# A change to a kernel

A Trainium2 kernel in Tile. Each change is traced through the code before it is run; then its result is given, and at the end why.

## The inputs

From the reference program:

~~~python
D_MODEL = 1024
BATCH = 1
SEQ = 1024
DEPTH = 1
CHUNK = 64
PLE_DIM = 256
HEAD_DIM = 64
SWA_HEADS = 8
SWA_KV_HEADS = 2
SWA_GROUP = SWA_HEADS // SWA_KV_HEADS
WINDOW = 128
SWA_BLOCK = WINDOW
FOX_HEADS = 8
FOX_BLOCK = 128
D_FF = 4 * D_MODEL
N_BRANCH = 2
RMS_EPS = 1e-6
SWA_Q = SWA_HEADS * HEAD_DIM
SWA_KV = SWA_KV_HEADS * HEAD_DIM
FOX_W = FOX_HEADS * HEAD_DIM
GATE_W = N_BRANCH * D_MODEL
SPLIT_POINTS = tuple(np.cumsum([SWA_Q, SWA_KV, SWA_KV, FOX_W, FOX_W, FOX_W, FOX_HEADS]).tolist())
D_IN = SPLIT_POINTS[-1] + GATE_W
N_MIXERS = 2
N_POOL_LAYERS = (DEPTH + N_MIXERS - 1) // N_MIXERS
N_GLA_LAYERS = DEPTH // N_MIXERS
POOL_WIDTH = D_MODEL
POOL_WINDOWS = (2, 4, 8, 16)
POOL_GROUPS = len(POOL_WINDOWS)
POOL_GROUP_DIM = POOL_WIDTH // POOL_GROUPS
GLA_HEADS = 4
GLA_KEY_WIDTH = D_MODEL // 2
GLA_VALUE_WIDTH = D_MODEL
GLA_HEAD_K = GLA_KEY_WIDTH // GLA_HEADS
GLA_HEAD_V = GLA_VALUE_WIDTH // GLA_HEADS
GLA_GATE_RANK = 16
GLA_GATE_NORMALIZER = 16.0
def setup_inputs(seed=0):
    out = dict(first_inputs(seed))
    for name, value in second_inputs(seed + 1).items():
        if name != "x":
            out[name + "_2"] = value
    return out
def setup_inputs(seed=0):
    import zlib
    import numpy as np
    out = dict(_drawn_inputs(seed))
    spreads = {}
    factors = {'g_mix': 7.282,
     'swa_sinks': 8.0,
     'g_mlp': 3.03,
     'g_ple': 8.0,
     'norm_w_2': 4.33,
     'pool_group_b_2': 5.348,
     'final_norm_w_2': 2.831}
    for name, (base, spread) in spreads.items():
        noise = np.random.default_rng([zlib.crc32(name.encode()), seed]).standard_normal(out[name].shape)
        drawn = base * np.exp(spread * noise) if base else spread * noise
        out[name] = __import__('jax').numpy.asarray(drawn.astype(out[name].dtype))
    for name, factor in factors.items():
        out[name] = (out[name] * factor).astype(out[name].dtype)
    return out
~~~

## The kernel

This version passes the check below. Parts that the changes do not touch are left out, as marked.

~~~python
from contextlib import ExitStack
from itertools import chain
import numpy as np
import concourse.bass as bass
import concourse.tile as tile
from concourse import mybir
from concourse._compat import with_exitstack
F32 = mybir.dt.float32
F32R = mybir.dt.float32r
ACTF = mybir.ActivationFunctionType
ALU = mybir.AluOpType
P = 128
S = 1024
D = 1024
KT = D // P
NH = S // 512
HD = 64
HEADS = 8
DFF = 4096
CH = 4
NCHUNK = DFF // (CH * P)
EPS = 1e-6
BIG = 3.0e38
PAGES = 44
NT2 = 12
IN_ORDER = [("s", 2), ("s", 3)]
for _p, _n in enumerate((2, 3, 3, 3, 5)):
    _g = sum(k == "g" for k, _ in IN_ORDER)
    IN_ORDER += [("g", _g + i) for i in range(_n)]
    IN_ORDER += [("v", _p), ("q", _p), ("k", _p)] if _p < 4 else []
class Pending:
    def __init__(self):
        self.seqs = []
    def defer(self, *steps):
        self.seqs.append(list(steps))
    def tick(self):
        for seq in list(self.seqs):
            seq.pop(0)()
            if not seq:
                self.seqs.remove(seq)
    def flush(self):
        while self.seqs:
            self.tick()
@with_exitstack
def block_kernel(ctx: ExitStack, tc: tile.TileContext, a: dict):
    nc = tc.nc
    pg = ctx.enter_context(tc.tile_pool(name="pg", bufs=PAGES))
    t2p = ctx.enter_context(tc.tile_pool(name="t2p", bufs=NT2))
    cst = ctx.enter_context(tc.tile_pool(name="cst", bufs=1))
    sm = ctx.enter_context(tc.tile_pool(name="sm", bufs=8))
    dmp = ctx.enter_context(tc.tile_pool(name="dmp", bufs=2))
    psp = ctx.enter_context(tc.tile_pool(name="psp", bufs=8, space=bass.MemoryType.PSUM))
    drm = ctx.enter_context(tc.tile_pool(name="drm", bufs=1, space=bass.MemoryType.DRAM))
    ctx.enter_context(tc.manual_schedule())
    uid = [0]
    def nop():
        pass
    def nm(s):
        uid[0] += 1
        return f"{s}_{uid[0]}"
    def page(dt=F32, name="pg"):
        return pg.tile([P, 1024], dt, tag="pg", name=nm(name))
    def half(dt=F32, name="t2"):
        return t2p.tile([P, 512], dt, tag="t2", name=nm(name))
    def bank(name="ps"):
        return psp.tile([P, 512], F32, tag="ps", name=nm(name))
    def small(n, name="sm"):
        return sm.tile([P, n], F32, tag=f"sm{n}", name=nm(name))
    def f32(ap):
        return ap.bitcast(F32)
    V, A, G, T = nc.vector, nc.scalar, nc.gpsimd, nc.tensor
    pend = Pending()
    defer, tick = pend.defer, pend.tick
    def mm(out, lhsT, rhs, start, stop):
        T.matmul(out, lhsT=lhsT, rhs=rhs, start=start, stop=stop)
    def load(out, in_):
        nc.sync.dma_start(out=out, in_=in_)
    def store(out, in_):
        defer(nop, nop, nop, lambda: nc.sync.dma_start(out=out, in_=in_))
    def const(name, shape):
        t = cst.tile(shape, F32, name=name)
        load(t, a[name])
        return t
    units = []
    def add_units(name, n):
        first = len(units)
        for i in range(n):
            units.append(a[name][i])
        return list(range(first, first + n))
    U_first = add_units("w_first", 4)
    U_in = add_units("w_in", 30)
    U_plep = add_units("w_plep", 2)
    U_bra = add_units("w_bra", 4)
    U_brb = add_units("w_brb", 4)
    U_mix = add_units("w_mix", 8)
    U_ff1, U_ff2 = [], []
    for c in range(NCHUNK):
        for i in range(CH):
            U_ff1.append(len(units))
            units.append(a["w_ff1"][c * CH + i])
        for i in range(CH):
            U_ff2.append(len(units))
            units.append(a["w_ff2"][c * CH + i])
    U_pleg = add_units("w_pleg", 8)
    U_pin, U_grp = [], []
    for i in range(16):
        U_pin.append(len(units))
        units.append(a["w_pin"][i])
        if i in (3, 11):
            U_grp.append(len(units))
            units.append(a["w_grp"][len(U_grp) - 1])
    U_pout = add_units("w_pout", 8)
    raw, hi_t, lo_t = {}, {}, {}
    ptr = {"dma": 0, "split": 0}
    pool_share = {"n": 0}
    fast = U_first + U_ff2[:CH] + U_pin[:3] + U_grp
    def w_dma(i):
        while ptr["dma"] <= min(i, len(units) - 1):
            j = ptr["dma"]
            raw[j] = page(F32, "wr")
            load(raw[j], units[j])
            ptr["dma"] += 1
    def w_lo(j):
        pool_share["n"] += 1
        eng = V if pool_share["n"] % 3 == 0 or j in fast else G
        eng.tensor_tensor(out=lo_t[j], in0=raw.pop(j), in1=f32(hi_t[j]), op=ALU.subtract)
    def w_split(j, now=False):
        hi_t[j] = page(F32R, "wh")
        lo_t[j] = page(F32R, "wl")
        def s_hi():
            A.copy(out=hi_t[j], in_=raw[j])
        def s_lo():
            w_lo(j)
        if now:
            s_hi()
            s_lo()
        else:
            defer(s_hi, s_lo)
    def w_ahead(split_to, dma_to, now=False):
        w_dma(max(dma_to, split_to))
        while ptr["split"] <= min(split_to, len(units) - 1):
            w_split(ptr["split"], now)
            ptr["split"] += 1
    def w_need(i):
        w_ahead(i, i, now=True)
        while i in raw:
            tick()
        return hi_t[i], lo_t[i]
    def w_drop(i):
        del hi_t[i], lo_t[i]
    mhalf = cst.tile([P, 1], F32, name="mhalf")
    G.memset(mhalf, -0.5)
    A.activation(out=small(1, "warm"), in_=mhalf, func=ACTF.Square)
    gmix = const("g_mix", [P, KT])
    xT, uh, ul = {}, {}, {}
    def prep_x(k):
        uh[k], ul[k] = page(F32R, "uh"), page(F32R, "ul")
        for c in ([slice(0, 512), slice(512, 1024)] if k == 0 else [slice(0, 1024)]):
            A.activation(out=uh[k][:, c], in_=xT[k][:, c], func=ACTF.Identity, scale=gmix[:, k:k + 1])
            V.scalar_tensor_tensor(out=ul[k][:, c], in0=xT[k][:, c], scalar=gmix[:, k:k + 1], in1=f32(uh[k][:, c]),
                                   op0=ALU.mult, op1=ALU.subtract)
    def sq_x(k):
        A.activation(out=xT[k], in_=xT[k], func=ACTF.Square)
        if k:
            V.tensor_tensor(out=xT[0], in0=xT[0], in1=xT[k], op=ALU.add)
            del xT[k]
    raw[0], xT[0] = page(F32, "wr"), page(F32, "xT")
    ptr["dma"] = 1
    for t, src in ((xT[0], a["xT"][0]), (raw[0], units[0])):
        load(t[:, 0:512], src[:, 0:512])
    load(xT[0][:, 512:1024], a["xT"][0][:, 512:1024])
    load(raw[0][:, 512:1024], units[0][:, 512:1024])
    for k in range(1, KT):
        if k % 2 == 0:
            w_dma(k // 2)
        xT[k] = page(F32, "xT")
        load(xT[k], a["xT"][k])
    ident = const("ident", [P, P])
    tri = const("tri", [P, P])
    ones = cst.tile([P, P], F32, name="ones")
    G.memset(ones, 1.0)
    wf_raw = half(F32, "wfr")
    load(wf_raw[:, 0:64], a["w_f"])
    wf = page(F32R, "wf")
    wfv = wf.rearrange("p (k c) -> p k c", k=KT)
    def prep_forget():
        G.memset(f32(wf), 0.0)
        rv = wf_raw[:, 0:64].rearrange("p (k c) -> p k c", k=KT)
        A.copy(out=wfv[:, :, 0:8], in_=rv)
        V.tensor_tensor(out=wfv[:, :, 8:16], in0=rv, in1=f32(wfv[:, :, 0:8]), op=ALU.subtract)
    bfor = const("b_forget", [P, HEADS])
    sink = const("sinks", [P, HEADS])
    cmask = const("cmask", [P, P])
    poolb = const("pool_b", [P, KT])
    pools = const("pool_s", [P, KT])
    rcnt = const("rcnt", [P, 64])
    def rsqrt_mean(ss, r=None):
        n = ss.shape[1]
        t = small(n, "rt")
        V.tensor_scalar(out=t, in0=ss, scalar1=1.0 / D, scalar2=EPS, op0=ALU.mult, op1=ALU.add)
        r = small(n, "rr") if r is None else r
        G.tensor_tensor(out=r, in0=t, in1=mhalf.to_broadcast([P, n]), op=ALU.pow)
        return r
    grp_ps = [[bank("g0") for _ in range(2)] for _ in range(3)]
    def first_cols(k, m):
        c = slice((k % 2) * 512 + m * P, (k % 2) * 512 + (m + 1) * P)
        return hi_t[k // 2][:, c], lo_t[k // 2][:, c]
    r_b = page(F32, "r_b")
    r1 = cst.tile([P, KT], F32, name="r1")
    def root_x():
        ps = bank("ss")
        for t in range(KT):
            mm(ps[:, t:t + 1], xT[0][:, t * P:(t + 1) * P], ones[:, 0:1], True, True)
        rsqrt_mean(ps[:, 0:KT], r1)
        xT.clear()
    def spread(r, dst, hf):
        ps = bank("rb")
        for j in range(4):
            t = hf * 4 + j
            T.matmul(ps[:, j * P:(j + 1) * P], lhsT=r[:, t:t + 1].to_broadcast([P, P]), rhs=ident, start=True, stop=True)
        V.tensor_copy(out=dst[:, hf * 512:(hf + 1) * 512], in_=ps)
    hi_t[0], lo_t[0] = page(F32R, "wh"), page(F32R, "wl")
    ptr["split"] = 1
    V.tensor_copy(out=hi_t[0][:, 0:512], in_=raw[0][:, 0:512])
    prep_x(0)
    V.tensor_tensor(out=lo_t[0][:, 0:512], in0=raw[0][:, 0:512], in1=f32(hi_t[0][:, 0:512]), op=ALU.subtract)
    A.copy(out=hi_t[0][:, 512:1024], in_=raw[0][:, 512:1024])
    V.tensor_tensor(out=lo_t[0][:, 512:1024], in0=raw[0][:, 512:1024], in1=f32(hi_t[0][:, 512:1024]), op=ALU.subtract)
    del raw[0]
    w_dma(1)
    for k in range(KT):
        if k + 1 < KT:
            if k % 2 == 1:
                w_ahead(k // 2 + 1, k // 2 + 2, now=True)
            prep_x(k + 1)
        sq_x(k)
        for m in range(3):
            lh, ll = first_cols(k, m)
            for h in range(2):
                mm(grp_ps[m][h], lh, uh[k][:, h * 512:(h + 1) * 512], k == 0, False)
            for h in range(2):
                mm(grp_ps[m][h], lh, ul[k][:, h * 512:(h + 1) * 512], False, False)
            for h in range(2):
                mm(grp_ps[m][h], ll, uh[k][:, h * 512:(h + 1) * 512], False, k == KT - 1)
            if k == KT - 1 and m == 0:
                root_x()
        if k == 5:
            prep_forget()
    spread(r1, r_b, 0)
    spread(r1, r_b, 1)
    def act_pairs(h):
        return [(uh[k][:, h * 512:(h + 1) * 512], ul[k][:, h * 512:(h + 1) * 512]) for k in range(KT)]
    def ws_half(ps, wts, acts):
        n = len(wts)
        for k in range(n):
            (wh, wl), (xh, xl) = wts[k], acts[k]
            mm(ps, wh, xh, k == 0, False)
            mm(ps, wh, xl, False, False)
            mm(ps, wl, xh, False, k == n - 1)
            yield 0.65
    def ws_both(ps, wts, acts):
        n = len(wts)
        for k in range(n):
            wh, wl = wts[k]
            for h in range(2):
                mm(ps[h], wh, acts[h][k][0], k == 0, False)
            for h in range(2):
                mm(ps[h], wh, acts[h][k][1], False, False)
            for h in range(2):
                mm(ps[h], wl, acts[h][k][0], False, k == n - 1)
            yield 1.3
    def drive(gen):
        for _ in gen:
            tick()
    def w_cols(u, nk=KT, c=P):
        hv = hi_t[u].rearrange("p (k c) -> p k c", k=nk)
        lv = lo_t[u].rearrange("p (k c) -> p k c", k=nk)
        return lambda m: [(hv[:, k, m * P:(m + 1) * P], lv[:, k, m * P:(m + 1) * P]) for k in range(nk)]
    def as_rows(ps, acts, wts):
        n = len(acts)
        for k in range(n):
            (xh, xl), (wh, wl) = acts[k], wts[k]
            for f in range(2):
                mm(ps[f], xh, wh[:, f * 512:(f + 1) * 512], k == 0, False)
            for f in range(2):
                mm(ps[f], xh, wl[:, f * 512:(f + 1) * 512], False, False)
            for f in range(2):
                mm(ps[f], xl, wh[:, f * 512:(f + 1) * 512], False, k == n - 1)
            yield 1.3
    def split_page(src, n=1, name="sp"):
        h, l = page(F32R, name + "h"), page(F32R, name + "l")
        A.copy(out=h, in_=src)
        V.tensor_tensor(out=l, in0=src, in1=f32(h), op=ALU.subtract)
        return h, l
    HS = [slice(0, 64), slice(64, 128)]
    def evac_qk(ps, hf, scale, tiles):
        t = half(F32, "qk")
        c = slice(hf * 512, (hf + 1) * 512)
        V.scalar_tensor_tensor(out=t, in0=ps, scalar=scale, in1=r_b[:, c], op0=ALU.mult, op1=ALU.mult)
        def s_hi():
            for hd in range(2):
                A.copy(out=tiles[hd][HS[hd], c], in_=t[HS[hd]])
        def s_lo():
            for hd in range(2):
                V.tensor_tensor(out=tiles[hd][HS[1 - hd], c], in0=t[HS[hd]],
                                in1=f32(tiles[hd][HS[hd], c]), op=ALU.subtract)
        return s_hi, s_lo
    def evac_q(ps, hf, tiles):
        defer(*evac_qk(ps, hf, -(HD ** -0.5), tiles))
    def evac_k(ps, hf, X, Y):
        s_hi, s_lo = evac_qk(ps, hf, 1.0, X)
        c = slice(hf * 512, (hf + 1) * 512)
        def s_swap():
            for hd in range(2):
                for i in range(2):
                    nc.sync.dma_start(out=f32(Y[hd][HS[i], c]), in_=f32(X[hd][HS[1 - i], c]))
        defer(s_hi, s_lo, s_swap)
    def evac_v(ps, hf):
        t = half(F32, "vT")
        c = slice(hf * 512, (hf + 1) * 512)
        V.tensor_tensor(out=t, in0=ps, in1=r_b[:, c], op=ALU.mult)
        return t
    def v_turn(t, Vp):
        ps = bank("vt")
        for j in range(4):
            T.transpose(ps[:, j * P:(j + 1) * P], t[:, j * P:(j + 1) * P], ident)
        dst = Vp.rearrange("p (n c) -> p n c", c=P)
        src = ps.rearrange("p (n d) -> p n d", d=HD)
        def s_hi():
            A.copy(out=dst[:, :, 0:HD], in_=src)
        def s_lo():
            V.tensor_tensor(out=dst[:, :, HD:P], in0=src, in1=f32(dst[:, :, 0:HD]), op=ALU.subtract)
        defer(s_hi, s_lo)
# ... lines 334 to 339 left out
    def ev_first():
        for h in range(2):
            evac_k(grp_ps[0][h], h, swa["X"], swa["Y"])
        yield 0.0
        swaQ[0] = [page(F32R, "qS") for _ in range(2)]
        for h in range(2):
            evac_q(grp_ps[2][h], h, swaQ[0])
            yield 0.0
        for h in range(2):
            vts.append(evac_v(grp_ps[1][h], h))
            yield 0.0
        grp_ps.clear()
    done = set()
    c_dram = drm.tile([HEADS, S], F32, name="c_dram")
    oa_dram = drm.tile([4, P, 1024], F32, name="oa_dram")
    ob_dram = drm.tile([4, P, 1024], F32, name="ob_dram")
    def rest(n):
        for _ in range(n):
            yield 0.0
    def gen_forget():
# ... lines 360 to 404 left out
        yield 0.0
        V.scalar_tensor_tensor(out=L, in0=y, scalar=0.0, in1=q, op0=ALU.min, op1=ALU.subtract)
        yield 0.0
        yield from rest(8)
        ps = bank("cs")
        T.matmul(ps[:, 0:64], lhsT=tri, rhs=L, start=True, stop=False)
        for t in range(KT - 1):
            n = KT - 1 - t
            T.matmul(ps[:, (t + 1) * 8:64].rearrange("p (n h) -> p n h", n=n), lhsT=ones,
                     rhs=L[:, t * 8:(t + 1) * 8].unsqueeze(1).to_broadcast([P, n, HEADS]), start=False, stop=t == KT - 2)
        cc = half(F32, "cc")[:, 0:64]
        V.tensor_copy(out=cc.rearrange("p (h t) -> p h t", h=HEADS), in_=ps[:, 0:64].rearrange("p (t h) -> p h t", h=HEADS))
        yield from rest(4)
        ps = bank("ct")
        T.transpose(ps[0:64, 0:P], cc, ident)
        ct = half(F32, "ct")
        V.tensor_copy(out=ct[0:64, 0:P], in_=ps[0:64, 0:P])
        nc.sync.dma_start(out=c_dram.rearrange("h (t s) -> (h t) s", t=KT), in_=ct[0:64, 0:P])
        yield 0.1
    def gen_proj(u, evac):
        i = None if u is None else U_in[IN_ORDER.index(u)]
        if i is not None:
            w_need(i)
            w_ahead(i, i + 2)
            wts = w_cols(i)(0)
        else:
            wts = [first_cols(k, 3) for k in range(KT)]
            w_ahead(U_in[0], U_in[0] + 1)
        for hf in range(2):
            ps = bank("pj")
            for n, c in enumerate(ws_half(ps, wts, act_pairs(hf))):
                if n == 4 and i is not None and (hf == 0 or i == U_in[-1]):
                    w_ahead(i + 1 + hf, i + 2 + hf)
                yield c
            evac(ps, hf)
        if i is not None:
            w_drop(i)
        else:
            for j in U_first:
                w_drop(j)
    pair = {}
    def gen_pair(p):
        d = pair[p] = {}
        d["V"] = [page(F32R, "vF") for _ in range(2)]
        vt = {}
        def ev_v(ps, hf):
            vt[hf] = evac_v(ps, hf)
        yield from gen_proj(("v", p), ev_v)
        d["Q"] = [page(F32R, "qF") for _ in range(2)]
        n = 0
        for c in gen_proj(("q", p), lambda ps, hf: evac_q(ps, hf, d["Q"])):
            yield c
            n += 1
            if n in (2, 4):
                v_turn(vt[n // 2 - 1], d["V"][n // 2 - 1])
                yield 0.45
        d["X"] = [page(F32R, "kX") for _ in range(2)]
        d["Y"] = [page(F32R, "kY") for _ in range(2)]
        yield from gen_proj(("k", p), lambda ps, hf: evac_k(ps, hf, d["X"], d["Y"]))
    def gen_q(t):
        swaQ[t] = [page(F32R, "qS") for _ in range(2)]
        yield from gen_proj(("s", t) if t > 1 else None, lambda ps, hf: evac_q(ps, hf, swaQ[t]))
    def gen_start():
        side = chain(ev_first(), gen_forget())
        for c in chain(gen_q(1), gen_q(2), gen_q(3), gen_gate(0), gen_gate(1)):
            yield c
            yield next(side, 0.0)
        yield from side
    gate_dram = drm.tile([16, P, S], F32, name="gate_dram")
    def gen_gate(n):
        t = page(F32, "gate")
        def ev(ps, hf):
            c = slice(hf * 512, (hf + 1) * 512)
            V.tensor_tensor(out=t[:, c], in0=ps, in1=r_b[:, c], op=ALU.mult)
            if hf:
                store(gate_dram[n], t)
        yield from gen_proj(("g", n), ev)
    pp_dram = drm.tile([KT, P, D], F32, name="pp_dram")
    pT = []
    def gen_pT(split):
        for k in range(2):
            if split:
                pT[k] = split_page(pT[k], name="pT")
            else:
                pT.append(page(F32, "pT"))
                load(pT[k], a["pT"][k])
            yield 0.0
    oas = {}
    oar = {}
    def fetch_oa(i):
        oar[i] = page(F32, "oar")
        load(oar[i], oa_dram[i])
    def split_oa(i):
        u, hf = divmod(i, 2)
        oas[hf, u] = split_page(oar.pop(i), name="oa")
    def gen_ple():
        acts = pT
        for i in U_plep:
            w_need(i)
        w_ahead(U_plep[-1], U_bra[1])
        wts = [(hi_t[i], lo_t[i]) for i in U_plep]
        for t in range(KT):
            c = slice(t * P, (t + 1) * P)
            if t < 4:
                fetch_oa(t)
            ps = [bank("pp") for _ in range(2)]
            yield from as_rows(ps, [(h_[:, c], l_[:, c]) for h_, l_ in acts], wts)
            o = page(F32, "pp")
            A.copy(out=o[:, 0:512], in_=ps[0])
            V.tensor_copy(out=o[:, 512:1024], in_=ps[1])
            store(pp_dram[t], o)
            if 2 <= t < 6:
                split_oa(t - 2)
            if t >= 2:
                w_ahead(min(U_bra[0] + (t - 2) // 2, U_bra[2]), min(U_bra[1] + (t - 2) // 2, U_bra[3]))
        for i in U_plep:
            w_drop(i)
    negT = [page(F32, "negT") for _ in range(2)]
    swab = half(F32, "swab")
    load(swab[:, 0:256], a["swa_tab"])
    for h in range(HEADS):
        G.tensor_scalar(out=negT[h // 4][:, (h % 4) * 256:(h % 4 + 1) * 256], in0=swab[:, 0:256],
                        scalar1=2.0 ** (-8.0 * (h + 1) / HEADS), scalar2=None, op0=ALU.mult)
    oa = {}
    class Swa:
        LAGS = (0, 1, 3, 5)
        def __init__(self, u, g, n):
            self.u, self.g, self.n = u, g, n
            self.need = "start" if u else None
            self.cost = [0.45, 0.0, 0.45, 0.45]
        def s0(self):
            u, g, n = self.u, self.g, self.n
            base = max(n - 1, 0) * P
            w = 256 if n else P
            ps = bank("s")
            self.S = half(F32, "S")
            self.nm, self.z = small(2, "nm"), small(4, "z")
            for i in range(2):
                q = swaQ[2 * u + i][g][:, n * P:(n + 1) * P]
                o = ps[:, i * 256:(i + 1) * 256]
                mm(o, q, swa["X"][g][:, base:base + 256], True, False)
                mm(o, q, swa["Y"][g][:, base:base + 256], False, True)
            yield 0.45
            for i in range(2):
                h = 4 * g + 2 * u + i
                V.tensor_tensor_reduce(
                    out=self.S[:, i * 256:i * 256 + w], in0=ps[:, i * 256:i * 256 + w],
                    in1=negT[h // 4][:, (h % 4) * 256 + 256 - w:(h % 4 + 1) * 256], scale=1.0,
                    scalar=nsink[:, h:h + 1], op0=ALU.add, op1=ALU.min, accum_out=self.nm[:, i:i + 1])
            h = 4 * g + 2 * u
            V.tensor_tensor(out=self.z[:, 2:4], in0=sink[:, h:h + 2], in1=self.nm, op=ALU.add)
            for i in range(2):
                A.activation(out=self.S[:, i * 256:i * 256 + w], in_=self.S[:, i * 256:i * 256 + w],
                             func=ACTF.Exp, bias=self.nm[:, i:i + 1], scale=-1.0, accum_out=self.z[:, i:i + 1])
            A.activation(out=self.z[:, 2:4], in_=self.z[:, 2:4], func=ACTF.Exp)
        def s1(self):
            w = 256 if self.n else P
            V.tensor_tensor(out=self.z[:, 0:2], in0=self.z[:, 0:2], in1=self.z[:, 2:4], op=ALU.add)
            V.reciprocal(out=self.z[:, 0:2], in_=self.z[:, 0:2])
            sv = self.S.rearrange("p (i s) -> p i s", i=2)[:, :, 0:w]
            G.tensor_tensor(out=sv, in0=sv, in1=self.z[:, 0:2].unsqueeze(2).to_broadcast([P, 2, w]), op=ALU.mult)
            yield 0.0
        def s2(self):
            nk = 2 if self.n else 1
            ps = bank("t")
            for kt in range(nk):
                for i in range(2):
                    T.transpose(ps[:, (kt * 2 + i) * P:(kt * 2 + i + 1) * P],
                                self.S[:, i * 256 + kt * P:i * 256 + (kt + 1) * P], ident)
            yield 0.45
            self.ph, self.pl = half(F32R, "ph"), half(F32R, "pl")
            c = slice(0, nk * 256)
            A.copy(out=self.ph[:, c], in_=ps[:, c])
            V.tensor_tensor(out=self.pl[:, c], in0=ps[:, c], in1=f32(self.ph[:, c]), op=ALU.subtract)
        def s3(self):
            u, g, n = self.u, self.g, self.n
            nk = 2 if n else 1
            base = max(n - 1, 0)
            ps = bank("o")
            for kt in range(nk):
                j = base + kt
                v = swa["V"][j // 4].rearrange("p (t h c) -> p t h c", t=4, h=2)[:, j % 4, g]
                mm(ps[:, 0:256], v, self.ph[:, kt * 256:(kt + 1) * 256], kt == 0, False)
                mm(ps[:, 0:256], v, self.pl[:, kt * 256:(kt + 1) * 256], False, kt == nk - 1)
            yield 0.45
            if (u, n // 4) not in oa:
                oa[u, n // 4] = page(F32, "oa")
            t = half(F32, "ot")
            A.copy(out=t[0:64, 0:256], in_=ps[64:128, 0:256])
            dst = oa[u, n // 4].rearrange("p (t s) -> p t s", t=2)[HS[g], :, (n % 4) * P:(n % 4 + 1) * P]
            V.tensor_tensor(out=dst, in0=ps[0:64, 0:256].rearrange("p (t s) -> p t s", t=2),
                            in1=t[0:64, 0:256].rearrange("p (t s) -> p t s", t=2), op=ALU.add)
            if (u, n, g) == (1, 6, 0):
                fetch_c(0, 0)
            if n % 4 == 3 and g == 1:
                o = oa.pop((u, n // 4))
                store(oa_dram[u * 2 + n // 4], o)
    ob, cb = {}, {}
    def fetch_c(p, hd):
        if (p, hd) not in cb:
            cb[p, hd] = page(F32, "cb")
            load(cb[p, hd], c_dram[2 * p + hd:2 * p + hd + 1].to_broadcast([P, S]))
    class Fox:
        LAGS = (0, 1, 2, 3)
        def __init__(self, p, hd, Gq):
            self.p, self.hd, self.G = p, hd, Gq
            self.need = ("k", p)
            self.L = [256 * Gq + P, 256 * Gq + 2 * P]
            w = sum(sum(self.chunks(n)) for n in self.L) * 0.43 / 512
            self.cost = [w, 0.0, 0.109 * (4 * Gq + 3), 0.43 * (Gq + 1)]
        @staticmethod
        def chunks(n):
            if n <= 512:
                return [max(n, 256)]
            return [n - 256, 256] if n < 768 else [512, n - 512]
        def s0(self):
            p, hd, Gq = self.p, self.hd, self.G
            fetch_c(p, hd)
            if Gq == 2 and p * 2 + hd < 7:
                fetch_c(*divmod(p * 2 + hd + 1, 2))
            B = cb[p, hd]
            d = pair[p]
            if Gq < 2:
                t = page(F32, "S")
                self.S = [t[:, i * 512:(i + 1) * 512] for i in range(2)]
            else:
                self.S = [page(F32, "S") for _ in range(2)]
            self.z = small(2, "zf")
            for i in range(2):
                n, L = 2 * Gq + i, self.L[i]
                D_ = dmp.tile([P, P], F32, tag="dm", name=nm("dm"))
                G.tensor_tensor(out=D_, in0=B[:, L - P:L], in1=cmask, op=ALU.add)
                St = self.S[i]
                q = d["Q"][hd][:, n * P:(n + 1) * P]
                last, c0 = None, 0
                for w in self.chunks(L):
                    ps = bank("s")
                    mm(ps[:, 0:w], q, d["X"][hd][:, c0:c0 + w], True, False)
                    mm(ps[:, 0:w], q, d["Y"][hd][:, c0:c0 + w], False, True)
                    yield 0.43 * w / 512
                    cuts = [(c0, min(c0 + w, L - P), B), (max(c0, L - P), min(c0 + w, L), None)]
                    for x0, x1, b in cuts:
                        if x1 <= x0:
                            continue
                        nxt = small(1, "mi")
                        V.tensor_tensor_reduce(
                            out=St[:, x0:x1], in0=ps[:, x0 - c0:x1 - c0], in1=D_ if b is None else b[:, x0:x1], scale=1.0,
                            scalar=BIG if last is None else last, op0=ALU.add, op1=ALU.min, accum_out=nxt)
                        last = nxt
                    c0 += w
                A.activation(out=St[:, 0:L], in_=St[:, 0:L], func=ACTF.Exp, bias=last, scale=-1.0,
                             accum_out=self.z[:, i:i + 1])
        def s1(self):
            V.reciprocal(out=self.z, in_=self.z)
            for i, L in enumerate(self.L):
                if self.G < 2:
                    V.tensor_scalar(out=self.S[i][:, 0:L], in0=self.S[i][:, 0:L], scalar1=self.z[:, i:i + 1],
                                    scalar2=None, op0=ALU.mult)
                else:
                    G.tensor_tensor(out=self.S[i][:, 0:L], in0=self.S[i][:, 0:L],
                                    in1=self.z[:, i:i + 1].to_broadcast([P, L]), op=ALU.mult)
            yield 0.0
        def s2(self):
            nk = 2 * self.G + 2
            self.ph, self.pl = [], []
            for j0 in range(0, nk, 4):
                self.ph.append(page(F32R, "ph"))
                self.pl.append(page(F32R, "pl"))
                for j in range(j0, min(j0 + 4, nk), 2):
                    ps = bank("t")
                    blocks = [(j, 1), (j, 0), (j + 1, 1), (j + 1, 0)][:3 if j == nk - 2 else 4]
                    for n, (jj, i) in enumerate(blocks):
                        T.transpose(ps[:, n * P:(n + 1) * P], self.S[i][:, jj * P:(jj + 1) * P], ident)
                    yield 0.109 * len(blocks)
                    w = len(blocks) * P
                    c = slice((j - j0) * 256, (j - j0) * 256 + w)
                    A.copy(out=self.ph[-1][:, c], in_=ps[:, 0:w])
                    V.tensor_tensor(out=self.pl[-1][:, c], in0=ps[:, 0:w], in1=f32(self.ph[-1][:, c]), op=ALU.subtract)
                    if w < 512:
                        c = slice((j - j0) * 256 + w, (j - j0) * 256 + 512)
                        G.memset(f32(self.ph[-1][:, c]), 0.0)
                        G.memset(f32(self.pl[-1][:, c]), 0.0)
            self.S = None
        def s3(self):
            p, hd, Gq = self.p, self.hd, self.G
            nk = 2 * Gq + 2
            ps = bank("o")
            for j in range(nk):
                v = pair[p]["V"][j // 4].rearrange("p (t h c) -> p t h c", t=4, h=2)[:, j % 4, hd]
                c = slice((j % 4) * 256, (j % 4 + 1) * 256)
                mm(ps[:, 0:256], v, self.ph[j // 4][:, c], j == 0, False)
                mm(ps[:, 0:256], v, self.pl[j // 4][:, c], False, j == nk - 1)
                yield 0.215
            if p not in ob:
                ob[p] = page(F32, "ob")
            t = half(F32, "ot")
            A.copy(out=t[0:64, 0:256], in_=ps[64:128, 0:256])
            V.tensor_tensor(out=ob[p][HS[hd], Gq * 256:(Gq + 1) * 256], in0=ps[0:64, 0:256], in1=t[0:64, 0:256],
                            op=ALU.add)
            if hd == 1 and Gq == (0 if p == 3 else 3):
                src = ob.pop(p).rearrange("p (g i c) -> p g i c", i=2, c=P)
                dst = ob_dram[p].rearrange("p (g i c) -> p g i c", i=2, c=P)
                for i in range(2):
                    store(dst[:, :, i], src[:, :, 1 - i])
    attn_units = [Swa(u, g, n) for u in range(2) for n in range(KT) for g in range(2)]
    attn_units += [Fox(p, hd, Gq if (p, hd) != (3, 1) else 3 - Gq) for p in range(4) for hd in range(2) for Gq in range(4)]
    fillers = [("start", gen_start, 60.3)]
    for kind, n in IN_ORDER:
        if kind == "g" and n > 1:
            fillers.append((("g", n), lambda n=n: gen_gate(n), 10.4))
            if n in (12, 14):
                fillers.append((("pT", n), lambda n=n: gen_pT(n == 14), 0.0))
        elif kind == "k":
            fillers.append((("k", n), lambda n=n: gen_pair(n), 32.1))
    fillers.append(("ple", gen_ple, 20.8))
    fstate = {"cum": 0.0, "i": 0, "gen": None}
    def fill_step():
        if fstate["i"] >= len(fillers):
            return False
        if fstate["gen"] is None:
            fstate["gen"] = fillers[fstate["i"]][1]()
        try:
            fstate["cum"] += next(fstate["gen"])
            tick()
        except StopIteration:
            key = fillers[fstate["i"]][0]
            defer(nop, nop, nop, lambda: done.add(key))
            fstate["gen"] = None
            fstate["i"] += 1
        return True
    def fill_until(key):
        while key not in done:
            assert fill_step()
        pend.flush()
    LEAD, TAIL = 18.5, 12.0
    total_fill = sum(f[2] for f in fillers)
    total_attn = sum(sum(x.cost) for x in attn_units)
    def feed(x):
        while fstate["cum"] < LEAD + (total_fill - LEAD - TAIL) * x / total_attn:
            if not fill_step():
                break
    nsink = cst.tile([P, HEADS], F32, name="nsink")
    V.tensor_scalar(out=nsink, in0=sink, scalar1=-1.0, scalar2=None, op0=ALU.mult)
    feed(0.0)
    pend.flush()
    acum = 0.0
    N = len(attn_units)
    for step in range(N + 3):
        for st, lag in ((3, 5), (3, 3), (2, 3), (2, 2), (1, 1), (0, 0)):
            i = step - lag
            if not 0 <= i < N:
                continue
            x = attn_units[i]
            if lag != x.LAGS[st]:
                continue
            if st == 0 and x.need is not None and x.need not in done:
                fill_until(x.need)
            for c in getattr(x, f"s{st}")():
                acum += c
                tick()
                feed(acum)
                if step >= N - 1:
                    fill_step()
    while fstate["i"] < len(fillers):
        fill_step()
    uh.clear()
    ul.clear()
    def split_halves(src, dst, i):
        for hf in range(2):
            if (hf, i // 2) not in dst:
                dst[hf, i // 2] = (page(F32R, "bh"), page(F32R, "bl"))
            h_, l_ = (x[:, (i % 2) * 512:(i % 2 + 1) * 512] for x in dst[hf, i // 2])
            c = slice(hf * 512, (hf + 1) * 512)
            A.copy(out=h_, in_=src[:, c])
            V.tensor_tensor(out=l_, in0=src[:, c], in1=f32(h_), op=ALU.subtract)
    def inner_acts(d, hf):
        return [tuple(x[:, (i % 2) * 512:(i % 2 + 1) * 512] for x in d[hf, i // 2]) for i in range(4)]
    gt = {}
    def load_gate(n):
        if n < 16:
            gt[n] = page(F32, "gate")
            load(gt[n], gate_dram[n])
            A.activation(out=gt[n], in_=gt[n], func=ACTF.Sigmoid)
    obs, ya, mix = {}, {}, {}
    pend.flush()
    load_gate(0)
    for m in range(KT):
        i = U_bra[m // 2]
        w_need(i)
        load_gate(2 * m + 2)
        ps = [bank("ya") for _ in range(2)]
        w_ahead(min(i + 1 + m % 2, U_brb[-1]), i + 2)
        drive(ws_both(ps, w_cols(i, 4, 256)(m % 2), [inner_acts(oas, h) for h in range(2)]))
        for h in range(2):
            if (h, m // 2) not in ya:
                ya[h, m // 2] = page(F32, "ya")
            V.tensor_tensor(out=ya[h, m // 2][:, (m % 2) * 512:(m % 2 + 1) * 512], in0=ps[h],
                            in1=gt[2 * m][:, h * 512:(h + 1) * 512], op=ALU.mult)
        del gt[2 * m]
        if m % 2:
            w_drop(i)
        if m % 2 == 0:
            t = page(F32, "obr")
            load(t, ob_dram[m // 2])
            split_halves(t, obs, m // 2)
    oas.clear()
    gh_ = {}
    def load_half(j):
        if j < 16:
            hf, m = divmod(j, KT)
            gh_[j] = half(F32, "gth")
            load(gh_[j], gate_dram[2 * m + 1][:, hf * 512:(hf + 1) * 512])
            A.activation(out=gh_[j], in_=gh_[j], func=ACTF.Sigmoid)
    load_half(0)
    load_half(1)
    for hf in range(2):
        for m in range(KT):
            j = hf * KT + m
            if m % 2 == 0:
                mix[hf, m // 2] = (page(F32R, "mxh"), page(F32R, "mxl"))
            i = U_brb[m // 2]
            w_need(i)
            load_half(j + 2)
            ps = bank("yb")
            if hf == 0:
                w_ahead(min(i + 1, U_brb[-1]), min(i + 1, U_brb[-1]))
            elif m >= 2:
                w_ahead(U_mix[0] + m - 2, U_mix[0] + m - 1)
            drive(ws_half(ps, w_cols(i, 4, 256)(m % 2), inner_acts(obs, hf)))
            g = gh_.pop(j)
            V.tensor_tensor(out=g, in0=ps, in1=g, op=ALU.mult)
            def links(m=m, hf=hf, g=g):
                h_, l_ = (x[:, (m % 2) * 512:(m % 2 + 1) * 512] for x in mix[hf, m // 2])
                y = ya[hf, m // 2][:, (m % 2) * 512:(m % 2 + 1) * 512]
                def s0():
                    V.tensor_tensor(out=g, in0=g, in1=y, op=ALU.add)
                    if m % 2:
                        del ya[hf, m // 2]
                def s1():
                    A.copy(out=h_, in_=g)
                def s2():
                    V.tensor_tensor(out=l_, in0=g, in1=f32(h_), op=ALU.subtract)
                return s0, s1, s2
            defer(*links())
            if hf == 1 and m % 2:
                w_drop(i)
        for k2 in range(2):
            del obs[hf, k2]
    def half_acts(d, t):
        out = []
        for k in range(KT):
            h_, l_ = d[t // 4, k // 2]
            c = slice((k % 2) * 512 + (t % 4) * P, (k % 2) * 512 + (t % 4 + 1) * P)
            out.append((h_[:, c], l_[:, c]))
        return out
    def mov_acts(d, hf):
        out = []
        for k in range(KT):
            h_, l_ = d[hf, k // 2]
            c = slice((k % 2) * 512, (k % 2 + 1) * 512)
            out.append((h_[:, c], l_[:, c]))
        return out
    def bcast_row(name):
        t = page(F32, name)
        load(t, a[name].to_broadcast([P, D]))
        return t
    def turn(u, t, dst, rows=False):
        hf = t // 4
        if rows:
            dst[t] = (page(F32R, "th"), page(F32R, "tl"))
        for kq in range(2):
            ps = bank("tr")
            for kk in range(4):
                T.transpose(ps[:, kk * P:(kk + 1) * P], u[kq][:, kk * P:(kk + 1) * P], ident)
# ... lines 879 to 896 left out
    def row_acts(d, t):
        return [tuple(x[:, k * P:(k + 1) * P] for x in d[t]) for k in range(KT)]
    H = {}
    gml = bcast_row("g_mlp")
    def stat(src, ss):
        for q in range(2):
            j = half(F32, "sq")
            A.activation(out=j, in_=src[:, q * 512:(q + 1) * 512], func=ACTF.Square, accum_out=ss[:, q:q + 1])
    def add_halves(out, ss):
        v = ss.rearrange("p (t h) -> p t h", h=2)
        V.tensor_tensor(out=out.unsqueeze(2), in0=v[:, :, 0:1], in1=v[:, :, 1:2], op=ALU.add)
    def rsqrt_halves(ss, r):
        add_halves(r, ss)
        rsqrt_mean(r, r)
    class Turns:
        def __init__(self, dst, gain, rows=False):
            self.dst, self.gain, self.rows, self.next, self.u = dst, gain, rows, 0, None
        def make(self, upto):
            t = self.next
            if self.u is None and t < min(upto, KT):
                self.u = [half(F32, "u") for _ in range(2)]
                for q in range(2):
                    c = slice(q * 512, (q + 1) * 512)
                    V.tensor_tensor(out=self.u[q], in0=H[t][:, c], in1=self.gain[:, c], op=ALU.mult)
        def turn(self):
            if self.u is not None:
                turn(self.u, self.next, self.dst, self.rows)
                self.u = None
                self.next += 1
        def upto(self, t):
            while self.next < t:
                self.make(t)
                self.turn()
    def row_pairs(acts, wts):
        ps = [[bank("rp") for _ in range(2)] for _ in range(2)]
        def run():
            for k, (wh, wl) in enumerate(wts):
                for i in range(2):
                    xh, xl = acts[i][k]
                    for f in range(2):
                        mm(ps[i][f], xh, wh[:, f * 512:(f + 1) * 512], k == 0, False)
                    for f in range(2):
                        mm(ps[i][f], xl, wh[:, f * 512:(f + 1) * 512], False, False)
                    for f in range(2):
                        mm(ps[i][f], xh, wl[:, f * 512:(f + 1) * 512], False, k == len(wts) - 1)
                    yield 1.3
        return ps, run()
    def row_tiles(acts_of, wts, upto=KT):
        ps, run = row_pairs([acts_of(0), acts_of(1)], wts)
        for _ in run:
            yield 0, None
        yield 0, ps[0]
        yield 1, ps[1]
        for t in range(2, upto):
            ps = [bank("rt") for _ in range(2)]
            for _ in as_rows(ps, acts_of(t), wts):
                yield t, None
            yield t, ps
# ... lines 955 to 958 left out
    ss2, r2 = cst.tile([P, 2 * KT], F32, name="ss2"), cst.tile([P, KT], F32, name="r2")
    def load_x(t):
        if t < KT:
            H[t] = page(F32, "h")
            load(H[t], a["x"][t])
# ... lines 964 to 990 left out
    def root2():
        add_halves(r2, ss2)
        V.tensor_scalar(out=r2, in0=r2, scalar1=1.0 / D, scalar2=EPS, op0=ALU.mult, op1=ALU.add)
        V.reciprocal(out=r2, in_=r2)
    u3 = {}
    ss3 = cst.tile([P, 2 * KT], F32, name="ss3")
    r3 = cst.tile([P, KT], F32, name="r3")
    def ev_ff(ps, fh, fl, c):
        r = half(F32, "re")
        A.activation(out=r, in_=ps, func=ACTF.Relu)
        f = half(F32, "ff")
        def s0():
            V.scalar_tensor_tensor(out=f, in0=ps, scalar=0.0, in1=r, op0=ALU.max, op1=ALU.mult)
        def s1():
            A.copy(out=fh[:, c], in_=f)
        def s2():
            V.tensor_tensor(out=fl[:, c], in0=f, in1=f32(fh[:, c]), op=ALU.subtract)
        defer(s0, s1, s2)
    for c in range(NCHUNK):
        F = [(page(F32R, "fh"), page(F32R, "fl")) for _ in range(CH)]
# ... lines 1011 to 1077 left out
        F = None
# ... lines 1079 to 1083 left out
    x2_dram = drm.tile([KT, P, D], F32, name="x2_dram")
    u4 = {}
    ssf, ss4 = (cst.tile([P, 2 * KT], F32, name=x) for x in ("ssf", "ss4"))
    rf, r4 = (cst.tile([P, KT], F32, name=x) for x in ("rf", "r4"))
# ... lines 1088 to 1092 left out
    def load_pp(t):
        if t < KT:
            pp[t] = page(F32, "ppr")
            load(pp[t], pp_dram[t])
    def embed(t, ps):
        sg = [half(F32, "sg") for _ in range(2)]
        for f in range(2):
            c = slice(f * 512, (f + 1) * 512)
            A.activation(out=sg[f], in_=ps[f], func=ACTF.Sigmoid, scale=r3[:, t:t + 1])
            V.tensor_tensor(out=sg[f], in0=sg[f], in1=pp[t][:, c], op=ALU.mult)
            V.tensor_tensor(out=H[t][:, c], in0=sg[f], in1=H[t][:, c], op=ALU.add)
        del pp[t]
    def after(t):
        st = {}
        def s0():
            stat(H[t], ssf[:, 2 * t:2 * t + 2])
        def s1():
            rsqrt_halves(ssf[:, 2 * t:2 * t + 2], rf[:, t:t + 1])
        def s2():
            st["x"] = page(F32, "x2")
            if t < KT - 1:
                G.tensor_tensor(out=st["x"], in0=H[t], in1=rf[:, t:t + 1].to_broadcast([P, D]), op=ALU.mult)
                G.tensor_tensor(out=st["x"], in0=st["x"], in1=gf, op=ALU.mult)
            else:
                V.scalar_tensor_tensor(out=st["x"], in0=H[t], scalar=rf[:, t:t + 1], in1=gf, op0=ALU.mult, op1=ALU.mult)
        def s3():
            nc.sync.dma_start(out=x2_dram[t], in_=st["x"])
            stat(st["x"], ss4[:, 2 * t:2 * t + 2])
            st.clear()
        def s4():
            rsqrt_halves(ss4[:, 2 * t:2 * t + 2], r4[:, t:t + 1])
        def s5():
            G.tensor_tensor(out=r4[:, t:t + 1], in0=r4[:, t:t + 1], in1=rf[:, t:t + 1], op=ALU.mult)
# ... lines 1126 to 1160 left out
    Y = {}
    def pooled(ps, g):
        U = page(F32, "U")
# ... lines 1164 to 1166 left out
        win = 2 << g
        st = {"s": U, "w": 1}
        h_, l_ = page(F32R, "poh"), page(F32R, "pol")
        def dbl():
            s, w = st["s"], st["w"]
            n = page(F32, "win")
            V.tensor_tensor(out=n[:, w:S], in0=s[:, w:S], in1=s[:, 0:S - w], op=ALU.add)
            V.tensor_copy(out=n[:, 0:w], in_=s[:, 0:w])
            st["s"], st["w"] = n, 2 * w
        def mean():
            s = st["s"]
            o = page(F32, "po")
            V.scalar_tensor_tensor(out=o, in0=s, scalar=1.0 / win, in1=U, op0=ALU.mult, op1=ALU.subtract)
            V.tensor_tensor(out=s[:, 0:win], in0=s[:, 0:win], in1=rcnt[:, g * 16:g * 16 + win], op=ALU.mult)
            V.tensor_tensor(out=o[:, 0:win], in0=s[:, 0:win], in1=U[:, 0:win], op=ALU.subtract)
            st["o"] = o
        def s_hi():
            A.copy(out=h_, in_=st["o"])
        def s_lo():
            V.tensor_tensor(out=l_, in0=st["o"], in1=f32(h_), op=ALU.subtract)
            st.clear()
        defer(*([dbl] * (g + 1)), mean, s_hi, s_lo)
        return h_, l_
    def silu_gate(ps, m):
        o = page(F32, "sl")
        for h in range(2):
            c = slice(h * 512, (h + 1) * 512)
            s = half(F32, "sgm")
            V.tensor_tensor(out=o[:, c], in0=ps[h], in1=r_b4[:, c], op=ALU.mult)
            A.activation(out=s, in_=o[:, c], func=ACTF.Sigmoid)
            V.scalar_tensor_tensor(out=o[:, c], in0=o[:, c], scalar=pools[:, m:m + 1], in1=s,
                                   op0=ALU.mult, op1=ALU.mult)
        return o
# ... lines 1200 to 1258 left out
                def s1(m=m, c=c, y=y):
                    A.copy(out=Y[m][0][:, c], in_=y)
                def s2(m=m, c=c, y=y):
                    V.tensor_tensor(out=Y[m][1][:, c], in0=y, in1=f32(Y[m][0][:, c]), op=ALU.subtract)
# ... lines 1263 to 1269 left out
    def load_x2(t):
        if t < KT:
            H[t] = page(F32, "x2r")
            load(H[t], x2_dram[t])
    rl, ssl = cst.tile([P, KT], F32, name="rl"), cst.tile([P, 2 * KT], F32, name="ssl")
    fw = bcast_row("final_norm_w_2")
    def add_res(t, f, ps):
        c = slice(f * 512, (f + 1) * 512)
        V.tensor_tensor(out=H[t][:, c], in0=ps, in1=H[t][:, c], op=ALU.add)
    def finish(t):
        def s1():
            rsqrt_halves(ssl[:, 2 * t:2 * t + 2], rl[:, t:t + 1])
        def s2():
            V.scalar_tensor_tensor(out=H[t], in0=H[t], scalar=rl[:, t:t + 1], in1=fw, op0=ALU.mult, op1=ALU.mult)
            nc.sync.dma_start(out=a["out"][t], in_=H.pop(t))
        return lambda: stat(H[t], ssl[:, 2 * t:2 * t + 2]), s1, s2
    def y_acts(t):
        return [(Y[m][0][:, t * P:(t + 1) * P], Y[m][1][:, t * P:(t + 1) * P]) for m in range(KT)]
# ... lines 1288 to 1323 left out
def _tiles(w, nk):
    c = 1024 // nk
    K, N = w.shape
    return np.ascontiguousarray(w.reshape(nk, P, N // c, c).transpose(2, 1, 0, 3)).reshape(N // c, P, 1024)
# ... lines 1328 to 1383 left out
_NAMES = ["x", "p", "g_mix", "w_in", "b_forget", "swa_sinks", "w_br_swa", "w_br_fox", "w_mix_out", "g_mlp",
          "w_ff1", "w_ff2", "g_ple", "w_ple_gate", "w_ple_proj", "g_final", "norm_w_2", "pool_in_w_2",
          "pool_group_w_2", "pool_group_b_2", "pool_scale_2", "pool_out_w_2", "final_norm_w_2"]
def kernel(**inputs):
    import concourse.bacc as _bacc
    import concourse.tile as _tile
    from concourse.bass_utils import run_bass_kernel_spmd as _run
    nc = _bacc.Bacc("TRN2", target_bir_lowering=False, num_devices=1)
    laid = _layout(**{n: np.asarray(inputs[n]) for n in _NAMES})
    arrays, aps = {}, {}
    for name, v in laid.items():
        v = np.ascontiguousarray(v)
        arrays[f"in_{name}_dram"] = v
        aps[name] = nc.dram_tensor(f"in_{name}_dram", v.shape, F32, kind="ExternalInput").ap()
    aps["out"] = nc.dram_tensor("out_0_dram", (KT, P, D), F32, kind="ExternalOutput").ap()
# ... lines 1399 to 1403 left out
~~~

## The check

Each version is built for the chip and then run in the instruction-level simulator with its race detector on. The run must end, and the outputs must be finite and agree with the reference within bounds. A version can fail by a data race, a semaphore race, a deadlock, NaN or inf, wrong values, a read of memory that it has not written, or a refusal by the build. The simulator fills memory that was never written with NaN and refuses most reads of bytes that still belong to an earlier tile. Tile gives a tile its slot at its first write; tiles of one tag take their slots in the order in which the code first writes them, while other ready work may be reordered; a deadlock over slots is found when the kernel is built.

## Change 1, to the kernel above

~~~diff
--- before.py
+++ after.py
@@ -527,7 +527,7 @@
                         scalar1=2.0 ** (-8.0 * (h + 1) / HEADS), scalar2=None, op0=ALU.mult)
     oa = {}
     class Swa:
-        LAGS = (0, 1, 3, 5)
+        LAGS = (0, 1, 3, 6)
         def __init__(self, u, g, n):
             self.u, self.g, self.n = u, g, n
             self.need = "start" if u else None
@@ -605,7 +605,7 @@
             cb[p, hd] = page(F32, "cb")
             load(cb[p, hd], c_dram[2 * p + hd:2 * p + hd + 1].to_broadcast([P, S]))
     class Fox:
-        LAGS = (0, 1, 2, 3)
+        LAGS = (0, 1, 2, 4)
         def __init__(self, p, hd, Gq):
             self.p, self.hd, self.G = p, hd, Gq
             self.need = ("k", p)
@@ -750,7 +750,7 @@
     acum = 0.0
     N = len(attn_units)
     for step in range(N + 3):
-        for st, lag in ((3, 5), (3, 3), (2, 3), (2, 2), (1, 1), (0, 0)):
+        for st, lag in ((3, 6), (3, 4), (2, 3), (2, 2), (1, 1), (0, 0)):
             i = step - lag
             if not 0 <= i < N:
                 continue
~~~

### Trace

1. The hunks, in diff order.
 - `Swa.LAGS` goes from (0,1,3,5) to (0,1,3,6). It touches tag `t2` (`ph`, `pl`, `ot`; 12 slots) and the stage-3 bank.
 - `Fox.LAGS` goes from (0,1,2,3) to (0,1,2,4). It touches tag `pg` (`ph`, `pl`; 44 slots), `ob` and `ob_dram`.
 - The stage tuple becomes `((3, 6), (3, 4), (2, 3), (2, 2), (1, 1), (0, 0))`. `range(N + 3)` is untouched.

2. Does every stage find its pair? A stage runs only if `lag == x.LAGS[st]`. Swa matches (3,6),(2,3),(1,1),(0,0); Fox matches (3,4),(2,2),(1,1),(0,0). Each appears once and stage 3 precedes stage 2 in a step. For Swa unit 0, s0 is at step 0, s2 at 3 and s3 at 6, so `self.ph` exists before it is read. No stage is doubled.

3. Swa trips. There are 2*8*2 = 32 Swa units, indices 0 to 31, then 4*2*4 = 32 Fox units, so N = 64. The last Swa unit, 31, runs s3 at step 37. Its store to `oa_dram` is deferred by four ticks, and `fetch_oa` waits for the `ple` filler near the end. The Swa side completes.

4. Swa half slots. At the start of step k, `S` is held for k-3, k-2, k-1 (3), and `ph`/`pl` for k-6, k-5, k-4 (6): 9 against 7 before. In `gen_pair`, two `vT` tiles overlap, giving 11, within NT2 = 12. A `qk` tile appears only after both `v_turn` calls at n = 2 and 4. Some halves of `gen_forget` are in left-out lines, so the start phase cannot be totalled.

5. Fox pages. For Gq of 2 or 3, nk is 6 or 8, giving two `ph` and two `pl` pages. One more step holds up to 4 more. At the s2 of Gq = 3 ending a pair: `uh`/`ul` 16, `r_b` 1, old V 2, next pair 8, `cb` 1, `ob` 1, weights 4 to 5, gate up to 1, about 34 to 35. Adding `ph`/`pl` 8, S 2 and the next unit's S 1 gives 45 to 46 against 44. This is an oversubscription in code order.

6. Does step 5 close a cycle? A releasing reader is `s3` of the Gq = 2 unit on TensorE, first in the next step. The blocked writer is `A.copy` into `ph`. TensorE can go on while banks are free: two `t` banks, one or two filler banks and two `s` banks leave room for the `o` bank. Its operands `ph`/`pl` of Gq = 2 were written earlier, so it can release pages without the blocked copy. A build deadlock is possible, but this count does not prove it.

7. Fox trips by hand. Unit 32: s0 at step 32, s3 at 36. Unit 48: s3 at 52. Unit 62: s3 at 66. Unit 63: s2 at 65, s3 at 67. `range(64 + 3)` ends at step 66. Step 67 does not exist, so s3 of unit 63 never runs. Before, it ran at step 66.

8. What unit 63 owed. The list maps Gq to `3 - Gq` for (3,1), so unit 63 is Fox(3, 1, 0). Its s3 writes `ob[3][64:128, 0:256]` and meets `hd == 1 and Gq == (0 if p == 3 else 3)`. That branch alone calls `ob.pop(3)` and stores to `ob_dram[3]`. Units 60 to 62 have Gq = 3, 2, 1 and fail the test. All of `ob_dram[3]`, 128 x 1024 fp32, therefore stays unwritten.

9. Does anyone else fill or skip it? After the loop only fillers and `pend.flush()` run, and neither touches `ob`. At m = 6, `load(t, ob_dram[m // 2])` fetches `ob_dram[3]`, and `split_halves(t, obs, 3)` copies it into `obs[hf, 1]`. The DRAM bytes were never written, so the simulator holds NaN there. The loaded SBUF page is itself properly written by the DMA, with NaN as data.

10. Where the NaN goes. `ws_half(ps, ..., inner_acts(obs, hf))` contracts over four k entries, k = 3 being this block. Unless the run stops first, every `yb` column sum becomes NaN, hence `mix` and everything after it. No order of engines avoids this.

11. Weighing. The missing last stage is certain on every schedule; page pressure in step 5 could surface earlier as a slot deadlock but is only possible. The unwritten DRAM block could also be reported as an unwritten read, yet the DMA moves it as data and the NaN shows at the split and the matmuls. The forecast is NaN on the way to the output.

Verdict before the run: it produces NaN or inf (chance of passing: 2 in 100).

### Result

The version produced NaN or inf.

~~~text
NonfiniteError: ob_dram_386 has 131072 nan elements, 100%
~~~

## Trying a fix

Steps 7 to 9 found this fault. The 131072 NaN elements of `ob_dram_386` are 128 x 1024, the block `ob_dram[3]` that the stage 3 of unit 63, due at step 67, never stored. The repair must supply that step and keep both lags.

~~~diff
--- before.py
+++ after.py
@@ -750,5 +750,5 @@
     acum = 0.0
     N = len(attn_units)
-    for step in range(N + 3):
+    for step in range(N + 4):
         for st, lag in ((3, 6), (3, 4), (2, 3), (2, 2), (1, 1), (0, 0)):
             i = step - lag
~~~

With N = 64 the loop now ends at step 67, where unit 63 matches (3, 4), completes `ob[3]` and defers its store; `pend.flush()` issues it before `ob_dram[3]` is loaded. No lag above 4 applies to the last Fox units. The page pressure of step 5 remains, but the failing version was already built and ran past it, and the added step only consumes two `ph`/`pl` pages. A numeric or slot fault hidden so far is unlikely. Chance of passing: 93 in 100.

The patched version passed the check.

The pass confirms that the step bound was the fault and that both longer lags fit the slots; the patched version was not run on a chip. It cures the fault with no added wait and gives up no part of the change. In the forecast "only consumes two `ph`/`pl` pages" is false: `s3` also takes an `o` bank and an `ot` half, and `fill_step()` still runs there.

## Why change 1 failed

A step loop must reach, for every unit, its index plus its own largest lag, and here the last unit's sum is the greatest; the rule comes from the code, `i = step - lag` under `range(N + 3)`. Before the change 63 + 3 = 66 was just the last step. The NaN fill comes from the stated check. By the code a chip is harmed too: the omitted stores would leave whatever DRAM held, feeding the `yb` matmuls (not run).

The trace in hindsight. The forecast was right and by the true cause; steps 7 and 8 decided it and hold.

Step 11 is false in "the NaN shows at the split and the matmuls": the message names the DRAM tensor itself, so the checker objected there, likely on the load. Step 9 goes too far in "The loaded SBUF page is itself properly written by the DMA, with NaN as data": the run gives no sign that the page was filled before the error.

Step 5's page total includes a guess, "weights 4 to 5". The doubt that it left with step 6, a slot deadlock, is settled: the failing version was built and simulated, and the patched version passes with Fox still at lag 4. Step 4 left the start phase untotalled because lines of `gen_forget` are left out; the patched version keeps Swa at lag 6, so that longer hold passes as well.

To carry over. When a change raises a stage's lag in a software-pipelined loop, check that the last step reaches, for every unit, its index plus its own largest lag, and list what only the stages cut off would have stored. Here the lag of 6 belongs to `Swa` units alone and ends at step 37, so the last unit's own lag of 4 sets the bound.
